# Two-layer hybrid sequence block: decayed gated mixing, then rotary attention

A Trainium2 kernel in Tile, and a series of changes to it. Each change is traced through the code, then its result is given.

Tokens lie along the free dimension, 512 latent (`TL`) and 256 context (`TC`) columns, and the 1024 features are cut into `KT` = 8 blocks of 128 partitions. Layer 0 sums squares into `pst` with a ones matmul, forms `rstd`, applies the modulation columns `modc` that `mod_quarter` computes in `R`, and keeps the result as F32R hi/lo pairs in `HL` and `HC`. `mm3` multiplies such pairs in three passes that accumulate in PSUM; the first projection loop holds its sums in three `acc` tiles, and the heads run through `scores`, `decay`, `v_proj`, `pv` and `o_z`. `ps0` and `sb0` are then released, and layer 1 runs in `sb1` and `ps1`. Tile creates the semaphores and hands out the slots by tag (`big` three, `ch` one, `tmp` five), while `after(...)` adds same-engine issue edges.

## The inputs

The reference program's inputs, by name, type and shape:

~~~text
x: float32 [1, 512, 1024]
c: float32 [1, 1024]
ctx: float32 [1, 256, 1024]
c_ctx: float32 [1024]
ada_w: float32 [2, 1024, 3072]
ada_b: float32 [2, 3072]
norm_g: float32 [2, 1024]
ml_w_in: float32 [1, 1024, 8208]
ml_gate_b: float32 [1, 4, 4]
ml_head_g: float32 [1, 2048]
ml_w_out: float32 [1, 2048, 1024]
at_w_in: float32 [1, 1024, 2560]
at_q_g: float32 [1, 64]
at_k_g: float32 [1, 64]
at_sink: float32 [1, 16]
at_w_out: float32 [1, 1024, 1024]
sc_w_in: float32 [0, 1024, 4096]
sc_conv_w: float32 [0, 3, 1024]
sc_conv_b: float32 [0, 1024]
sc_w_out: float32 [0, 1024, 1024]
hg_w_in: float32 [0, 1024, 5120]
hg_f_b: float32 [0, 2, 1024]
hg_lb: float32 [0, 2, 2, 1024]
hg_head_g: float32 [0, 1024]
hg_w_out: float32 [0, 1024, 1024]
~~~

## The kernel

This version passes the check below. Parts that the changes do not touch are left out, as marked.

~~~python
from contextlib import ExitStack
import concourse.bass as bass
import concourse.tile as tile
from concourse import mybir
from concourse.masks import make_identity
from concourse._compat import with_exitstack
F32 = mybir.dt.float32
F32R = mybir.dt.float32r
BF16 = mybir.dt.bfloat16
I32 = mybir.dt.int32
AF = mybir.ActivationFunctionType
ALU = mybir.AluOpType
AX = mybir.AxisListType
P = 128
D = 1024
KT = D // P
TL = 512
TC = 256
T = TL + TC
EPS = 1e-6
NH0 = 4
MAGIC = 196608.0
CLAMP = 30.0
NEG = -30000.0
BIG = -(2.0**100)
WARM, WARM2 = 36, 8
HEAD0 = "ooodommommommommodd"
MODS = (None, (3, 3, 2, 2), (3, 3, 2, 2), (4, 0, 0, 0))
ACTN = 2
PLAN = (
    ("q", 1, 0, 4),
    ("z", 1, 1, 5),
    ("q", 2, 7, 11),
    ("z", 2, 12, 16),
    ("q", 3, 15, 19),
    ("z", 3, 24, 24),
    ("w", 0, 10, 10),
    ("w", 1, 18, 23),
    ("w", 2, 28, 31),
    ("w", 3, 31, 31),
)
LO, LZ = ((1, 1), (0, 0)), ((0, 0), (1, 1))
LQ = ((1, 0), (1, 1), (0, 1), (0, 0))
LG = ((1, 0), (0, 1), (1, 0), (1, 0))
LW = ((1, 1), (1, 1), (1, 0), (1, 1))
RS0 = 1.34 * 2.0**62
PASSES = ((0, 0), (0, 1), (1, 0))
@with_exitstack
def hybrid_kernel(ctx: ExitStack, tc: tile.TileContext, a: dict, out: bass.AP, dbg=None):
    nc = tc.nc
    ve, se, ge, te, sy = nc.vector, nc.scalar, nc.gpsimd, nc.tensor, nc.sync
    dbg = dbg or {}
    sb = ctx.enter_context(tc.tile_pool(name="sb", bufs=1))
    dr = ctx.enter_context(tc.tile_pool(name="dr", bufs=1, space=bass.MemoryType.DRAM))
    sb0 = tc.alloc_tile_pool(name="sb0", bufs=1, reuse_waits="tile")
    ps0 = tc.alloc_tile_pool(name="ps0", bufs=1, space=bass.MemoryType.PSUM, reuse_waits="tile")
    cnt = [0]
    def mk(pool, shape, dt, tag, bufs=1, name=None):
        cnt[0] += 1
        return pool.tile(shape, dt, tag=tag, bufs=bufs, name=f"{name or tag}{cnt[0]}")
    def t_(shape, dt, tag, bufs=1):
        return mk(sb, shape, dt, tag, bufs)
    def t0(shape, dt, tag, bufs=1):
        return mk(sb0, shape, dt, tag, bufs)
    def big(name):
        return mk(ps0, [P, 1024], F32, "big", 3, name)
    def ch(name):
        return mk(ps0, [P, 1024], F32, "ch", 1, name)
    def tmp(n=T, dt=F32):
        return t0([P, n], dt, "tmp", 5)
    def f32(ap):
        return ap.bitcast(F32)
    def copy(eng, dst, src):
        if eng is se:
            se.copy(dst, src)
        else:
            eng.tensor_copy(dst, src)
    def split(src, hi, lo, he=None, le=None):
        copy(he or se, hi, src)
        return (le or ve).tensor_sub(lo, src, f32(hi))
    def tri(dst, src, d, nb):
        sgn = 1 - 2 * d
        ge.affine_select(out=dst, in_=src, pattern=[[0, nb], [sgn, P]], compare_op=ALU.is_ge,
                         fill=NEG, base=0, channel_multiplier=-sgn)
    vga, vgb = t0([P, 3072], F32, "vga"), t0([P, 3072], F32, "vgb")
# ... lines 86 to 95 left out
    def load_x(small=()):
        xs = [t_([P, 4, T], F32, n) for n in ("xa", "xb")]
        for j in range(KT):
            sy.dma_start(xs[j // 4][:, j % 4], a["xin"][:, j])
            for dst, src in small[j : j + 1]:
                sy.dma_start(dst, src)
        return xs, [xs[j // 4][:, j % 4] for j in range(KT)]
    _, x = load_x(small)
    loaded = [0]
    def ada0(c):
        r = []
        for i in range(4):
            st = stage[loaded[0] % len(stage)]
            loaded[0] += 1
            sy.dma_start(st, a["ada0"][c, i])
            r += [st[:, 0:TL], st[:, TL : 2 * TL]]
        return r
    st0 = [ada0(0)]
    ge.memset(ccol, 0.0)
    ones = t0([P, P], F32, "ones")
    ge.memset(ones, 1.0)
    zero = tmp()[:, 0:P]
    ge.memset(zero, 0.0)
    onesr = t0([P, P], F32R, "onesr")
    ve.tensor_copy(onesr, ones)
    zeror = t0([P, P], F32R, "zeror")
    ve.tensor_copy(zeror, zero)
    ident = t_([P, P], F32, "ident")
    make_identity(nc, ident)
    sel2 = t0([P, 2], F32, "sel2")
    ve.tensor_reduce(sel2, ident.rearrange("p (g r) -> p r g", g=4)[:, 0:2], axis=AX.X, op=ALU.add)
    tiny = t0([P, 1], F32, "tiny")
    ge.memset(tiny, 1e-37)
    modc = t_([P, 2, 3, KT, 2], F32, "modc")
    bp1 = t_([P, 2, KT], F32, "bp1")
    def load_w(src, le=None, he=None, raw=None):
        if raw is None:
            raw = t_([P, 1024], F32, "wraw", 2)
        sy.dma_start(raw, src)
        hi = t_([P, 1024], F32R, "whi", 3)
        lo = t_([P, 1024], F32R, "wlo", 3)
        split(raw, hi, lo, he, le)
        return [w.rearrange("p (k c) -> p k c", k=4) for w in (hi, lo)]
    def load_unit(arr, le=(0, 0)):
        return [load_w(arr[hf], (ve, ge)[le[hf]]) for hf in range(2)]
    def after(*insts):
        st = ExitStack()
        for i in insts:
            st.enter_context(tc.issue_after(getattr(i, "ins", i)))
        return st
    def mm3(outs, w, ms, first, last):
        for i, (s, m) in enumerate(PASSES):
            for o, mv in zip(outs, ms):
                te.matmul(o, w[s], mv[m], start=first and i == 0, stop=last and i == 2)
    def rsqrt(dst, v, y, w, prev=None, tiny=0.0):
        if prev is not None:
            with after(prev):
                tbl = se.preload_act_table_set("natural_log_exp_and_others")
            with after(tbl):
                se.activation(y, v, AF.Ln, bias=tiny)
        else:
            se.activation(y, v, AF.Ln)
        exp = se.activation(y, y, AF.Exp, scale=-0.5)
        ve.tensor_mul(w, y, y)
        ve.scalar_tensor_tensor(w, w, -0.5, v, ALU.mult, ALU.mult)
        return exp, ve.scalar_tensor_tensor(dst, w, 1.5, y, ALU.add, ALU.mult)
    def dots(layer, part, j, src, c2, vecs=(0, 1)):
        for v in vecs:
            junk = t0([P, 1024], BF16, "junk", 1)
            ve.tensor_tensor_reduce(
                out=junk, in0=src, in1=c2[:, v], scale=1.0, scalar=0.0,
                op0=ALU.mult, op1=ALU.add, accum_out=modc[:, layer, part, j, v : v + 1])
    def mod_quarter(R, srcs, c):
        for kk in range(2):
            for g in range(4):
                te.matmul(R[32 * g : 32 * g + 32], ccol[:, 4 * kk + g], srcs[4 * kk + g], start=kk == 0, stop=kk == 1)
        rt = tmp()[:, 0:TL]
        se.copy(rt, R)
        for q in range(4):
            te.matmul(R[:, 2 * q : 2 * q + 2], rt[:, q * P : (q + 1) * P], sel2, start=True, stop=True)
        js = slice(2 * c, 2 * c + 2)
        p4 = R[:, 0:8].rearrange("p (r j v) -> p r j v", r=2, v=2)
        ve.tensor_add(modc[:, 0, 0, js], p4[:, 0], adab[:, 0, 0, js, None].to_broadcast([P, 2, 2]))
        m = modc[:, 0, 1, js]
        ve.tensor_add(m, p4[:, 1], bp1[:, 0, js, None].to_broadcast([P, 2, 2]))
        ve.tensor_mul(m, m, ng[:, 0, js, None].to_broadcast([P, 2, 2]))
    HL = HC = None
    def hparts(k, lat=True, cx=True):
        r = []
        if lat:
            r.append((HL[:, 0, k], HL[:, 1, k]))
        if cx:
            r.append((HC[:, 0, k], HC[:, 1, k]))
        return r
    pst = ch("pstat")
    def warm(dst, n):
        for _ in range(n):
            te.matmul(dst[:, 0:TL], zeror, zeror[:, None, :].to_broadcast([P, 4, P]), start=True, stop=True)
    warm(pst, WARM)
    lastadd = []
    for js in ((0, 1, 2, 3), (4, 5), (6, 7)):
        for j in js:
            q = tmp()
            lastsq = se.activation(q, x[j], AF.Square)
            if j == 1:
                se.activation(csil, csil, AF.Silu)
                ve.tensor_copy(ccol[:, :, 0:2], csil.rearrange("p v k -> p k v"))
            if j == js[0]:
                ss = q
            else:
                with after(*lastadd):
                    lastadd = [ve.tensor_add(ss, ss, q)]
        for l, r in ((0, TL), (TL, T)):
            laststat = te.matmul(pst[:, l:r], ones, ss[:, l:r], start=(j == 3), stop=(j == 7))
    with after(*lastadd):
        ve.tensor_scalar(bp1, adab[:, :, 1], 1.0, None, op0=ALU.add)
    rstd = t0([P, T], F32, "bc0")
    v_, y_, w_ = tmp(), tmp(), tmp()
    def rs(l, r, prev=None):
        ve.tensor_scalar(v_[:, l:r], pst[:, l:r], 1.0 / D, EPS, op0=ALU.mult, op1=ALU.add)
        return rsqrt(rstd[:, l:r], v_[:, l:r], y_[:, l:r], w_[:, l:r], prev)
    rstd_exp, _ = rs(0, TL, lastsq)
    rs(TL, T)
    R = ch("R")
    mod_quarter(R[:, 0:TL], st0[0], 0)
    HL = t_([P, 2, KT, TL], F32R, "HL")
    HC = t_([P, 2, KT, TC], F32R, "HC")
    def enter(j, v, xr, hf):
        l, r = ((0, TL), (TL, T))[v]
        se.activation(hf[:, l:r], xr[:, l:r], AF.Identity,
                      scale=modc[:, 0, 1, j, v : v + 1], bias=modc[:, 0, 0, j, v : v + 1])
        dst = (HL, HC)[v]
        split(hf[:, l:r], dst[:, 0, j], dst[:, 1, j])
    wgt = t0([P, 3072], F32R, "s")
    acc = [big("pqk") for _ in range(3)]
    pbw = t0([P, 1024], F32R, "pb")
    warm(acc[0], WARM2)
    wq = [[load_w(a["w0"][0, u, 0]), None] for u in range(2)]
    st0.append(ada0(1))
    wq[0][1] = load_w(a["w0"][0, 0, 1])
    st0.append(ada0(2))
    raw = t_([P, 1024], F32, "wraw", 2)
    sy.dma_start(raw, a["w0"][0, 1, 1])
    split(raw, wgt[:, 2048:3072], pbw)
    wq[1][1] = [w.rearrange("p (k c) -> p k c", k=4) for w in (wgt[:, 2048:3072], pbw)]
    st0.append(ada0(3))
    wg = [wgt[:, i * 1024 : (i + 1) * 1024].rearrange("p (k c) -> p k c", k=KT) for i in range(2)]
    raw = t_([P, 1024], F32, "wraw", 2)
    sy.dma_start(raw, a["wg"])
    split(raw, wgt[:, 0:1024], wgt[:, 1024:2048])
    lastmm = None
    for j in range(KT):
        if j % 2 and j < KT - 1:
            c = j // 2 + 1
            with after(lastmm):
                mod_quarter(R[:, c % 2 * TL : c % 2 * TL + TL], st0[c], c)
        xr, hf = tmp(), tmp()
        ve.tensor_mul(xr, x[j], rstd)
        enter(j, 0, xr, hf)
        enter(j, 1, xr, hf)
        st, sp = j == 0, j == KT - 1
        hl, hc = hparts(j)
        wj = [[[wq[u][j // 4][m][:, j % 4, f * P : (f + 1) * P] for m in range(2)] for f in range(2)] for u in range(2)]
        for u in range(2):
            for f in range(2):
                mm3((acc[u][:, f * TL : (f + 1) * TL],), wj[u][f], [hl], st, sp)
        if j == 0:
            for u in range(2):
                te.matmul(acc[2][:, u * TL : (u + 1) * TL], zeror, zeror[:, None, :].to_broadcast([P, 4, P]),
                          start=True, stop=False)
        for u in (1, 0):
            for f in range(2):
                for i, (wi, m) in enumerate(PASSES):
                    lastmm = te.matmul(acc[2][:, u * TL + f * TC : u * TL + (f + 1) * TC], wj[u][f][wi], hc[m],
                                       start=False, stop=sp and f == 1 and i == 2)
    pg = ch("pgate")
    for j in range(KT):
        mm3((pg[:, 0:TL], pg[:, TL:T]), (wg[0][:, j], wg[1][:, j]), hparts(j), j == 0, j == KT - 1)
    c_d = dr.tile([16, P], F32, name="c_d")
    crow = t0([16, P], F32, "crow")
    qkp = t0([P, 6144], F32R, "qkp")
    qk = qkp.rearrange("p (m f t) -> p m f t", m=4, f=2)
    def evac(u, lat):
        for f in range(2):
            src = acc[u][:, f * TL : (f + 1) * TL] if lat else acc[2][:, u * TL + f * TC : u * TL + (f + 1) * TC]
            split(src, *(qk[:, 2 * u + m, f, 0:TL] if lat else qk[:, 2 * u + m, f, TL:T] for m in range(2)))
    evac(0, True)
    evac(1, False)
    evac(0, False)
    evac(1, True)
    pt = ch("pct")[0:16, 0:P]
    te.transpose(pt, csil.rearrange("p v k -> p (v k)"), ident)
    se.copy(crow, pt)
    sy.dma_start(c_d, crow)
    negM_d = dr.tile([64, T], F32, name="negM_d")
    mexp_d = dr.tile([64, T], F32, name="mexp_d")
    gcol = t0([P, 6, 8], F32, "gcol")
    ebcol = t0([P, 6, 8], F32, "ebcol")
    def gates(pg):
        rows = t0([P, 3072], F32, "vgb")
        f, i_, t2, t3 = [rows[0:64, i * T : (i + 1) * T] for i in range(4)]
        t4, f2 = tmp()[0:64], tmp()[0:64]
        se.activation(f, pg[0:64, 0:T], AF.Identity, bias=gb[0:64])
        se.activation(i_, pg[64:128, 0:T], AF.Identity, bias=gb[64:128])
        ve.tensor_scalar(t2, f, CLAMP, 0.0, op0=ALU.add, op1=ALU.min)
        ve.tensor_scalar(f, f, -CLAMP, None, op0=ALU.max)
        se.activation(f, f, AF.Exp, scale=-1.0)
        se.activation(f, f, AF.Ln, bias=1.0)
        ve.tensor_sub(f, t2, f)
        ve.tensor_scalar(t2, f, MAGIC, MAGIC, op0=ALU.add, op1=ALU.subtract)
        ve.tensor_sub(f, f, t2)
        def scan(dst, src, op):
            for r, (c0, l0) in ((slice(0, 32), (slice(TL, T), slice(0, TL))),
                                (slice(32, 64), (slice(T - 1, TL - 1, -1), slice(TL - 1, None, -1)))):
                ve.tensor_tensor_scan(dst[r, c0], src[r, c0], src[r, c0], 0.0, op0=op, op1=ALU.bypass)
                last = dst[r, T - 1 : T] if r.start == 0 else dst[r, TL : TL + 1]
                ve.tensor_tensor_scan(dst[r, l0], src[r, l0], src[r, l0], last, op0=op, op1=ALU.bypass)
        scan(t3, t2, ALU.add)
        scan(t2, f, ALU.add)
# ... lines 315 to 328 left out
        sy.dma_start(mexp_d, fa)
        for src, dst in ((f, gcol), (i_, ebcol)):
            pt = ch("pgt")
            for b in range(6):
                te.transpose(pt[:, b * 64 : (b + 1) * 64], src[:, b * P : (b + 1) * P], ident[0:64, 0:64])
            p3 = pt[:, 0:384].rearrange("p (b c) -> p b c", b=6)
            for d in range(2):
                gates.last = ve.tensor_copy(dst[:, :, 4 * d : 4 * d + 4], p3[:, :, 32 * d : 32 * d + 4])
    def proj_ft(unit, f, name):
        pb = big(name)
        for k in range(KT):
            hi, lo = unit[k // 4]
            c = slice(f * P, (f + 1) * P)
            mm3((pb[:, 0:TL], pb[:, TL:T]), (hi[:, k % 4, c], lo[:, k % 4, c]), hparts(k), k == 0, k == KT - 1)
        return pb
    def q_k(h, between):
        qkp = t0([P, 6144], F32R, "qkp")
        v = qkp.rearrange("p (m f t) -> p m f t", m=4, f=2)
        for u in range(2):
            unit = load_unit(a["w0"][h, u])
            for f in range(2):
                pb = proj_ft(unit, f, "pqk")
                if u == f == 0:
                    between()
                split(pb[:, 0:T], v[:, 2 * u, f], v[:, 2 * u + 1, f])
        return qkp, v
    def scores(v):
        s = t0([P, 3584], F32, "s")
        for b in (4, 5, 0, 1, 2, 3):
            pb = big("psc")
            ks = slice(b * P, (b + 1) * P)
            for f in range(2):
                w = (v[:, 2, f, ks], v[:, 3, f, ks])
                lat, cx = [[(v[:, 0, f, l:r], v[:, 1, f, l:r])] for l, r in ((0, TL), (TL, T))]
                if b < 4:
                    mm3((pb[:, 0:TL],), w, lat, f == 0, f == 1)
                else:
                    mm3((pb[:, 0:TL], pb[:, TL:T]), w, lat + cx, f == 0, f == 1)
            o, n = (b * TL, TL) if b < 4 else (2048 + (b - 4) * T, T)
            scores.last = se.mul(s[:, o : o + n], pb[:, 0:n], 0.0625)
        return s
    def decay(h, s, qkp):
# ... lines 371 to 374 left out
        def col(t, b, d):
            return t[:, b, 4 * d + h : 4 * d + h + 1]
        def rows(d):
            nM[d] = t0([P, T], F32, f"bc{d}")
            sy.dma_start(nM[d], negM_d[32 * d + h : 32 * d + h + 1].partition_broadcast(P))
            nD[d] = tmp()
            tri(nD[d].rearrange("p (b t) -> p b t", t=P), nM[d].rearrange("p (b t) -> p b t", t=P), d, 6)
        def ebl(d, b, *ranges):
            e = tmp()
            l, r = b * P, (b + 1) * P
            se.activation(e[:, l:r], nD[d][:, l:r], AF.Exp, bias=col(gcol, b, d))
            for lo, hi in ranges:
                se.activation(e[:, lo:hi], nM[d][:, lo:hi], AF.Exp, bias=col(gcol, b, d))
            return e
        def mul(dst, e, d, b, s_ap):
            ve.scalar_tensor_tensor(dst, e, col(ebcol, b, d), s_ap, ALU.mult, ALU.mult)
        def den_split(acc):
            hl = [tmp(T, F32R), tmp(T, F32R)]
            split(acc, hl[0], hl[1])
            return hl
        def floor(d):
            f = t0([P, T], F32, f"bc{d}")
            sy.dma_start(f, mexp_d[32 * d + h : 32 * d + h + 1].partition_broadcast(P))
            return f
        def den_mm(hl, floor, den):
            pd = ch("pden")
            for i in range(2):
                for lo, hi in ((0, TL), (TL, T)):
                    te.matmul(pd[:, lo:hi], onesr, hl[i][:, lo:hi], start=(i == 0), stop=(i == 1))
            t = tmp()
            se.activation(t, pd[:, 0:T], AF.Abs)
            ve.tensor_max(den, t, floor)
            return den
        rows(1)
        acc = tmp()
        e = ebl(1, 4, (0, TL))
        mul(B4, e[:, 0:640], 1, 4, S4[:, 0:640])
# ... lines 412 to 414 left out
        mul(B5[:, TL:640], e[:, 640:T], 1, 5, S5[:, 640:T])
        ge.tensor_add(acc[:, 0:TL], B4[:, 0:TL], B5[:, 0:TL])
        ge.tensor_add(acc[:, TL:640], B4[:, TL:640], S5[:, TL:640])
        ge.tensor_copy(acc[:, 640:T], B5[:, TL:640])
        for b in range(4):
            sj = s[:, b * TL : (b + 1) * TL]
# ... lines 421 to 423 left out
            if b:
                mul(sj[:, 0:l], e[:, 0:l], 1, b, sj[:, 0:l])
                ge.tensor_add(acc[:, 0:l], acc[:, 0:l], sj[:, 0:l])
        ge.tensor_add(acc[:, 0:TL], acc[:, 0:TL], pbt[:, 0:TL])
        hl = den_split(acc)
        fl = floor(1)
        yield
        db = den_mm(hl, fl, t0([P, T], F32, "rowt"))
        rows(0)
        acc = tmp()
        e = ebl(0, 4, (0, TL), (640, T))
        mul(S4, e, 0, 4, S4)
        e = ebl(0, 5, (0, TL))
        mul(S5[:, 0:TL], e[:, 0:TL], 0, 5, S5[:, 0:TL])
        mul(S5[:, 640:T], e[:, 640:T], 0, 5, S5[:, 640:T])
        ge.tensor_add(acc[:, 0:TL], S4[:, 0:TL], S5[:, 0:TL])
        ge.tensor_copy(acc[:, TL:640], S4[:, TL:640])
        ge.tensor_add(acc[:, 640:T], S4[:, 640:T], S5[:, 640:T])
        for b in range(4):
            sj = s[:, b * TL : (b + 1) * TL]
            l, r = b * P, (b + 1) * P
            e = ebl(0, b, *([(r, TL)] if b < 3 else []))
            mul(sj[:, l:TL], e[:, l:TL], 0, b, sj[:, l:TL])
            ge.tensor_add(acc[:, l:TL], acc[:, l:TL], sj[:, l:TL])
        hl = den_split(acc)
        fl = floor(0)
        yield
        df = den_mm(hl, fl, fl)
        ve.reciprocal(df, df)
        ve.tensor_mul(df, df, db)
# ... lines 454 to 469 left out
        for b in (4, 5, 0, 1, 2, 3):
            o, n = (b * TL, TL) if b < 4 else (2048 + (b - 4) * T, T)
            hi, lo = qkp[:, o : o + n], plo[b]
            split(s[:, o : o + n], hi, lo)
            pl[b] = (hi, lo)
        yield pl, db
    def v_proj(h, vv):
        def load(c):
            w = load_w(a["w0"][h, 2 + c // 2, c % 2])
            return [m.rearrange("p a b -> p (a b)").rearrange("p (k e) -> p k e", k=2) for m in w]
        ws = [load(0), load(1)]
        yield
        pbs = [big("pv") for _ in range(3)]
        acc = [pbs[n // 2][:, TL * (n % 2) : TL * (n % 2) + TL] for n in range(6)]
        for c in range(4):
            w = ws[c]
            for n in range(6):
                for k in (2 * c, 2 * c + 1):
                    hk = [(HL[:, m, k, n * P : (n + 1) * P] if n < 4 else HC[:, m, k, (n - 4) * P : (n - 3) * P])
                          for m in range(2)]
                    mm3((acc[n],), hk, [(w[0][:, k % 2], w[1][:, k % 2])], k == 0, k == KT - 1)
                if c == 3:
                    split(acc[n], vv[0][:, n], vv[1][:, n])
                if c == 0 and n == 1:
                    yield
            if c < 2:
                ws.append(load(c + 2))
            yield
    def pv(vv, pl, db, s):
        H = s[:, 0 : 4 * T].rearrange("p (e t) -> p e t", e=4)
        ss = tmp()
        for e in range(4):
            pb = big("ppv")
            ec = slice(e * P, (e + 1) * P)
            for n, b in enumerate((4, 5, 0, 1, 2, 3)):
                hi, lo = pl[b]
                for i, (v, m) in enumerate(((0, hi), (0, lo), (1, hi))):
                    te.matmul(pb[:, 0:TL], vv[v][:, b, ec], m[:, 0:TL], start=(n == 0 and i == 0), stop=(n == 5 and i == 2))
                    if b >= 4:
                        te.matmul(pb[:, TL:T], vv[v][:, b, ec], m[:, TL:T], start=(n == 0 and i == 0), stop=(n == 1 and i == 2))
            se.copy(H[:, e], pb[:, 0:T])
            if e == 0:
                se.activation(ss, pb[:, 0:T], AF.Square)
            else:
                sq = tmp()
                lastsq = se.activation(sq, pb[:, 0:T], AF.Square)
                (ge if e < 3 else ve).tensor_add(ss, ss, sq)
        hl = [tmp(T, F32R), tmp(T, F32R)]
        split(ss, hl[0], hl[1])
        return H, (H, hl, lastsq, db)
    def normalise(H, hl, lastsq, db):
        pb = ch("pss")
        for i in range(2):
            for lo, hi in ((0, TL), (TL, T)):
                te.matmul(pb[:, lo:hi], onesr, hl[i][:, lo:hi], start=(i == 0), stop=(i == 1))
        v = tmp()
        ve.scalar_tensor_tensor(v, pb[:, 0:T], 1.0 / 512, db, ALU.mult, ALU.add)
        r = t0([P, T], F32, "bc0")
        rsqrt(r, v, tmp(), tmp(), lastsq, tiny)
        for e in range(4):
            (ge if e % 2 else ve).tensor_mul(H[:, e], H[:, e], r)
    def o_z(h, finish, pre=None, between=None):
# ... lines 532 to 537 left out
        for half in range(2):
            uo = load_unit(a["w0"][h, 4 + 2 * half], (0, 0) if h else LO[half])
            so = []
            for f in range(2):
                pb = proj_ft(uo, f, "po")
                if half == f == 0 and between:
                    between()
                t = so_t[f]
                se.activation(t, pb[:, 0:T], AF.Tanh, scale=0.5)
                so.append(t)
                if pre:
                    pre(2 * half + f, t)
                if not h:
                    yield
            if h:
                yield
            uz = load_unit(a["w0"][h, 5 + 2 * half], (0, 0) if h else LZ[half])
            for f in range(2):
                e = 2 * half + f
                pb = proj_ft(uz, f, "pz")
                t = tmp() if h else xb[:, 2 + f]
                for l, r in [(TL, T), (0, TL)] if h == 3 and e == 3 else [(0, T)]:
                    se.activation(t[:, l:r], pb[:, l:r], AF.Tanh, scale=0.5)
                    ve.scalar_tensor_tensor(t[:, l:r], t[:, l:r], 1.0, pb[:, l:r], ALU.add, ALU.mult)
                    finish(e, t, so[f], l, r)
                if not h:
                    yield
            if h:
                yield
    def w_out(h, g, parts, done=None, ws=None):
        for u in range(4):
            hi, lo = ws[u] if ws else load_w(a["wo0"][h, u], ge)
            for f in range(2):
                dt = 2 * u + f
                pb = big("pwo")
                c = slice(f * P, (f + 1) * P)
                for e in range(4):
                    mm3([pb[:, l:r] for _, l, r in parts], (hi[:, e, c], lo[:, e, c]),
                        [(g[0][:, e, l:r], g[1][:, e, l:r]) for _, l, r in parts], e == 0, e == 3)
                for v, l, r in parts:
# ... lines 578 to 582 left out
    LAT, CTX = (0, 0, TL), (1, TL, T)
    def run(gen):
        for _ in gen:
            pass
# ... lines 587 to 591 left out
    def mods_at(rows, slots):
        nonlocal c2, stage
        c2 = rows.rearrange("p (v k) -> p v k", v=2)
        sy.dma_start(rows, c_d.rearrange("r k -> (r k)").partition_broadcast(P))
        stage = slots
    def mods(n):
        for _ in range(min(n, len(todo))):
            layer, part, j, nv = todo.pop(0)
            st = stage.pop(0)
            stage.append(st)
            sy.dma_start(st, a["ada"][layer, j, :, part])
            dots(layer, part, j, st, c2, range(nv))
    def mods_fix(*what):
        for layer, part, nv in what:
            m = modc[:, layer, part, :, 0:nv]
            b = (bp1[:, layer] if part == 1 else adab[:, layer, part])[:, :, None].to_broadcast([P, KT, nv])
            ve.tensor_add(m, m, b)
            if part == 1:
                ve.tensor_mul(m, m, ng[:, layer, :, None].to_broadcast([P, KT, nv]))
# ... lines 611 to 613 left out
    def keep(e, t, so, l, r):
        ve.scalar_tensor_tensor(xa[:, e], so, 1.0, t, ALU.add, ALU.mult)
# ... lines 616 to 618 left out
    next(dec)
    first = [gates.last, scores.last]
    for what in HEAD0:
        if what == "o":
# ... lines 623 to 625 left out
        else:
            with after(*first):
                mods(1)
            first = []
    vgb = t0([P, 3072], F32R, "vgb")
    vv = [t_([P, 6, 512], F32R, "xb"), vgb.rearrange("p (t e) -> p t e", t=6)]
    run(v_proj(0, vv))
    H, norm = pv(vv, *pl, s)
    def gate0():
        nonlocal g, xs, x
        normalise(*norm)
        g = [m.rearrange("p (e t) -> p e t", e=4) for m in (t0([P, 3072], F32R, "vga"), vgb)]
        for e in range(4):
            t = tmp()
            ve.scalar_tensor_tensor(t, xa[:, e], hg[:, e : e + 1], H[:, e], ALU.mult, ALU.mult)
            split(t, g[0][:, e], g[1][:, e])
        xs, x = load_x()
        mods_fix((0, 2, 2))
    for h in range(1, NH0):
# ... lines 645 to 665 left out
        def pre(e, so, H=H):
            ve.scalar_tensor_tensor(so, so, 1.0, H[:, e], ALU.add, ALU.mult)
        def gated(e, t, so, l, r, g=g, h=h):
            t = t[:, l:r]
            ve.scalar_tensor_tensor(t, t, hg[:, 4 * h + e : 4 * h + e + 1], so[:, l:r], ALU.mult, ALU.mult)
            split(t, g[0][:, e, l:r], g[1][:, e, l:r])
        rows = t0([P, 6144], F32, "qkp")
        mods_at(rows[:, 0:2048], [rows[:, 1024 * i : 1024 * i + 1024] for i in range(2, 6)])
# ... lines 674 to 676 left out
    def sums(part, ss):
        _, l, r = part
        def done(dt):
            if dt == 0:
                se.activation(ss, x[0][:, l:r], AF.Square)
            else:
                sq = tmp()[:, 0 : r - l]
                done.last = se.activation(sq, x[dt][:, l:r], AF.Square)
                ve.tensor_add(ss, ss, sq)
        return done
    def norm1(part, ss, h1, prev, pb, ones, scratch):
        v, l, r = part
        te.matmul(pb, ones, ss, start=True, stop=True)
        w = scratch()
        ve.tensor_scalar(w, pb, 1.0 / D, EPS, op0=ALU.mult, op1=ALU.add)
        rsqrt(ss, w, scratch(), scratch(), prev)
        for j in range(KT):
            xr = scratch()
            ve.tensor_mul(xr, x[j][:, l:r], ss)
            se.activation(xr, xr, AF.Identity, scale=modc[:, 1, 1, j, v : v + 1], bias=modc[:, 1, 0, j, v : v + 1])
            split(xr, h1[:, 0, j], h1[:, 1, j], se, ge if l != TC or j % 2 else ve)
    ss1 = [t0([P, TC], F32, "bc0"), t0([P, TC], F32, "bc1"), xs[1][:, 0, TL:T]]
    w3a, w3s = t0([P, 6, 4, 256], F32R, "qkp"), t0([P, 3584], F32R, "s")
    w3b = w3s[:, 0:2048].rearrange("p (m k c) -> p m k c", m=2, k=4)
    ws = []
    for u in range(4):
        hi, lo = (w3a[:, 2 * u], w3a[:, 2 * u + 1]) if u < 3 else (w3b[:, 0], w3b[:, 1])
        raw = t_([P, 1024], F32, "wraw", 2)
        sy.dma_start(raw, a["wo0"][3, u])
        split(raw.rearrange("p (k c) -> p k c", k=4), hi, lo)
        ws.append((hi, lo))
    kunit = load_unit(a["w1"][0])
    vunit = [load_w(a["w1"][1, 0])]
# ... lines 710 to 712 left out
    vh = [pbt[:, 0:1024], w3s[:, 2048:3072]]
    split(raw, *vh)
    vunit.append([m.rearrange("p (k c) -> p k c", k=4) for m in vh])
    HC, HL = t_([P, 2, KT, TC], F32R, "HC"), t_([P, 2, KT, TL], F32R, "HL")
    norms = []
    for part, ss, h1 in zip((CTX, (0, 0, TC), (0, TC, TL)), ss1, (HC, HL[:, :, :, 0:TC], HL[:, :, :, TC:TL])):
        sums_p = sums(part, ss)
        run(w_out(3, g, (part,), sums_p, ws))
        norms.append((part, ss, h1, sums_p.last))
        if len(norms) < 3:
            norm1(*norms[-1], ch("pstat")[:, 0:TC], ones, lambda: tmp()[:, 0:TC])
    ps0.release()
    sb0.release()
    sb1 = tc.alloc_tile_pool(name="sb1", bufs=1, reuse_waits="tile")
    ps1 = tc.alloc_tile_pool(name="ps1", bufs=1, space=bass.MemoryType.PSUM, reuse_waits="tile")
    def t1(shape, dt, tag, bufs=1):
        return mk(sb1, shape, dt, tag, bufs)
    def tmp1(dt=F32):
        return t1([P, TL], dt, "tmp1", 4)
    def bank(name, tag="b1", bufs=2):
        return mk(ps1, [P, 512], F32, tag, bufs, name)
    sy.dma_start(xs[0][:, :, TL:T], a["cs"])
    cos, sin = xs[0][:, 0:2, TL:T], xs[0][:, 2:4, TL:T]
    def two(ap):
        return ap.rearrange("p (a b) -> p a b", a=2)
# ... lines 738 to 756 left out
    def proj1(unit, h, dsts):
        for k in range(KT):
            w = unit[k // 4]
            for f, dst in enumerate(dsts):
                c = slice(f * P, (f + 1) * P)
                mm3((dst,), (w[0][:, k % 4, c], w[1][:, k % 4, c]), [(h[:, 0, k], h[:, 1, k])], k == 0, k == KT - 1)
    def heads4(unit, cx, g0, en, steps=1, slots=None):
        n = TC if cx else TL
# ... lines 765 to 778 left out
    def rope(qa, qb, en):
        t, u = tmp1(), tmp1()
        en.tensor_mul(two(u), two(qb), sin)
        en.tensor_mul(two(t), two(qa), sin)
        en.tensor_mul(two(qa), two(qa), cos)
        en.tensor_mul(two(qb), two(qb), cos)
        ve.tensor_sub(qa, qa, u)
        ve.tensor_add(qb, qb, t)
    def regroup(qa, qb, n):
        hl = dr.tile([2, 64, 4, n], F32, name=f"hl{cnt[0]}")
        for o, q in enumerate((qa, qb)):
            hi, lo = tmp1(F32R)[:, 0:n], q.bitcast(F32R)
            split(q, hi, lo)
            for m, src in enumerate((hi, lo)):
                sy.dma_start(hl[m, 32 * o : 32 * o + 32].rearrange("q i t -> (q i) t"), f32(src))
        return hl
    KH = t1([P, 4, T], F32R, "KH")
    KL = t1([P, 4, T], F32R, "KL")
    V = t1([P, 6, 4, P], F32R, "V")
    def keys(unit, part):
# ... lines 799 to 802 left out
        pn = bank("Lss", "po", 1)[:, 0:n]
        te.matmul(pn, bd, s0, start=True, stop=True)
        v_, y, w = tmp1()[:, 0:n], tmp1()[:, 0:n], tmp1()[:, 0:n]
        ve.tensor_scalar(v_, pn, 1.0 / 64, EPS, op0=ALU.mult, op1=ALU.add)
# ... lines 807 to 809 left out
        if v == 0:
            rope(qa, qb, ve)
        hl = regroup(qa, qb, n)
        for m, dst in ((1, KL), (0, KH)):
            for p in (0, 64):
                ge.dma_start(dst[p : p + 64, :, l:r], hl[m])
        yield
    def values(unit, blocks):
        for b in blocks:
            pv_ = bank("Lv", "T", 2)[:, 0:256]
            for k in range(KT):
                hk = [(HL[:, m, k, b * P : (b + 1) * P] if b < 4 else HC[:, m, k, (b - 4) * P : (b - 3) * P])
                      for m in range(2)]
                w = unit[k // 4]
                mm3((pv_,), hk, [(w[0][:, k % 4], w[1][:, k % 4])], k == 0, k == KT - 1)
            p3 = pv_.rearrange("p (g e) -> p g e", g=4)
            split(p3, V[:, b, :, 0:64], V[:, b, :, 64:128])
    def queries(g, slots=None):
        unit = load_unit(a["w1"][2 + 2 * g], LQ[g])
# ... lines 829 to 831 left out
        for n in range(4):
            te.matmul(pn[:, 4 * n : 4 * n + 4], s0[:, n * P : (n + 1) * P], bd[:, 0:4], start=True, stop=True)
        nrm = t1([P, 3, 16], F32, "nrm", 2)
        v, y, w = nrm[:, 0], nrm[:, 1], nrm[:, 2]
# ... lines 836 to 842 left out
        rope(qa, qb, ve)
        hl = regroup(qa, qb, TL)
        Q = t1([P, 4, TL], F32R, "Q", 2)
        for m in range(2):
            ge.dma_start(Q[64 * m : 64 * m + 64], hl[m])
        yield Q, y
    ones1 = t1([P, P], F32, "ones1")
# ... lines 850 to 874 left out
    def prob():
        i = prn[0] % 8
        prn[0] += 1
        return prow[:, i] if i < 6 else prow2[:, i - 6]
    def gate_z(g):
        unit = load_unit(a["w1"][3 + 2 * g], LG[g])
        sz = xs[1][:, :, TL:T] if g % 2 else szt
        for f in range(2):
            pz = bank("Lz")
            proj1([(m[:, :, f * P : (f + 1) * P], o[:, :, f * P : (f + 1) * P]) for m, o in unit], HL, (pz,))
            t = sz[:, 2 * f : 2 * f + 2]
            se.activation(t, two(pz), AF.Tanh, scale=0.5)
            ve.scalar_tensor_tensor(t, t, 1.0, two(pz), ALU.add, ALU.mult)
            yield sz
    def span(n):
        return max(n - 1, 0), min(n + 1, 3)
# ... lines 891 to 958 left out
    def w_out1(g, G):
        for u in range(2):
            w = [m.rearrange("p a b -> p (a b)").rearrange("p (e c) -> p e c", e=2) for m in load_w(a["wo1"][g, u], (ve, ge)[LW[g][u]])]
            for f in range(4):
                dt = 4 * u + f
                pb = bank("Lwo")
                c = slice(f * P, (f + 1) * P)
                for e in range(2):
                    mm3((pb,), (w[0][:, e, c], w[1][:, e, c]), [(G[:, 0, e], G[:, 1, e])], e == 0, e == 1)
                ve.scalar_tensor_tensor(x[dt][:, 0:TL], pb, modc[:, 1, 2, dt, 0:1], x[dt][:, 0:TL], ALU.mult, ALU.add)
            yield
# ... lines 970 to 988 left out
    LASTS = ((3, 1), (3, 3))
# ... lines 990 to 1023 left out
def layout(inp):
    import numpy as np
    d = {}
    C = np.ascontiguousarray
# ... lines 1028 to 1036 left out
    def unit(w):
        return w.reshape(2, 4, P, 256).transpose(0, 2, 1, 3).reshape(2, P, 1024)
# ... lines 1039 to 1057 left out
    def pick(c0, g):
        cols = [c0 + 64 * (4 * g + i) + idx[o] for o in range(2) for i in range(4)]
        cols = np.array(cols).reshape(2, 4, 32).transpose(0, 2, 1)
        return unit(w[:, cols.reshape(-1)])
# ... lines 1062 to 1068 left out
    d["bd"] = np.tile(np.eye(4, dtype=np.float32), (32, 32))
# ... lines 1070 to 1075 left out
def kernel(**inputs):
# ... lines 1077 to 1081 left out
    aps = {k: nc.dram_tensor(k, v.shape, mybir.dt.from_np(v.dtype), kind="ExternalInput").ap() for k, v in arrays.items()}
    o = nc.dram_tensor("out_0_dram", (KT, P, TL), F32, kind="ExternalOutput").ap()
# ... lines 1084 to 1089 left out
~~~

## The check

Each version is built for the chip and then run in the instruction-level simulator with its race detector on. The run must end, and the outputs must be finite and agree with the reference within bounds. A version can fail by a data race (a PSUM bank conflict among them), a semaphore race, a deadlock, NaN or inf, wrong values, a read of memory that it has not written, or a refusal by the build. The simulator fills memory that was never written with NaN and refuses most reads of bytes that still belong to an earlier tile. Tile gives a tile its slot at its first write; tiles of one tag take their slots in the order in which the code first writes them, while other ready work may be reordered; a deadlock over slots is found when the kernel is built.

## Change 1, to the kernel above

This one passes the check and is taken as given; some later changes start from it.

~~~diff
--- before.py
+++ after.py
@@ -23,7 +23,7 @@
 CLAMP = 30.0
 NEG = -30000.0
 BIG = -(2.0**100)
-WARM, WARM2 = 36, 8
+WARM, WARM2 = 36, 16
 HEAD0 = "ooodommommommommodd"
 MODS = (None, (3, 3, 2, 2), (3, 3, 2, 2), (4, 0, 0, 0))
 ACTN = 2
~~~

## Change 2, on top of change 1

~~~diff
--- before.py
+++ after.py
@@ -146,7 +146,8 @@
     def mm3(outs, w, ms, first, last):
         for i, (s, m) in enumerate(PASSES):
             for o, mv in zip(outs, ms):
-                te.matmul(o, w[s], mv[m], start=first and i == 0, stop=last and i == 2)
+                mm = te.matmul(o, w[s], mv[m], start=first and i == 0, stop=last and i == 2)
+        return mm
     def rsqrt(dst, v, y, w, prev=None, tiny=0.0):
         if prev is not None:
             with after(prev):
@@ -165,20 +166,23 @@
             ve.tensor_tensor_reduce(
                 out=junk, in0=src, in1=c2[:, v], scale=1.0, scalar=0.0,
                 op0=ALU.mult, op1=ALU.add, accum_out=modc[:, layer, part, j, v : v + 1])
-    def mod_quarter(R, srcs, c):
+    def mod_rows(R, srcs):
         for kk in range(2):
             for g in range(4):
                 te.matmul(R[32 * g : 32 * g + 32], ccol[:, 4 * kk + g], srcs[4 * kk + g], start=kk == 0, stop=kk == 1)
         rt = tmp()[:, 0:TL]
         se.copy(rt, R)
+        return rt
+    def mod_cols(R, rt, c):
         for q in range(4):
-            te.matmul(R[:, 2 * q : 2 * q + 2], rt[:, q * P : (q + 1) * P], sel2, start=True, stop=True)
+            mm = te.matmul(R[:, 2 * q : 2 * q + 2], rt[:, q * P : (q + 1) * P], sel2, start=True, stop=True)
         js = slice(2 * c, 2 * c + 2)
         p4 = R[:, 0:8].rearrange("p (r j v) -> p r j v", r=2, v=2)
         ve.tensor_add(modc[:, 0, 0, js], p4[:, 0], adab[:, 0, 0, js, None].to_broadcast([P, 2, 2]))
         m = modc[:, 0, 1, js]
         ve.tensor_add(m, p4[:, 1], bp1[:, 0, js, None].to_broadcast([P, 2, 2]))
         ve.tensor_mul(m, m, ng[:, 0, js, None].to_broadcast([P, 2, 2]))
+        return mm
     HL = HC = None
     def hparts(k, lat=True, cx=True):
         r = []
@@ -193,7 +197,7 @@
             te.matmul(dst[:, 0:TL], zeror, zeror[:, None, :].to_broadcast([P, 4, P]), start=True, stop=True)
     warm(pst, WARM)
     lastadd = []
-    for js in ((0, 1, 2, 3), (4, 5), (6, 7)):
+    for js in ((0, 1, 2, 3), (4, 5, 6, 7)):
         for j in js:
             q = tmp()
             lastsq = se.activation(q, x[j], AF.Square)
@@ -214,10 +218,13 @@
     def rs(l, r, prev=None):
         ve.tensor_scalar(v_[:, l:r], pst[:, l:r], 1.0 / D, EPS, op0=ALU.mult, op1=ALU.add)
         return rsqrt(rstd[:, l:r], v_[:, l:r], y_[:, l:r], w_[:, l:r], prev)
+    R = ch("R")
+    R = [R[:, 0:TL], R[:, TL : 2 * TL]]
+    rt = mod_rows(R[0], st0[0])
     rstd_exp, _ = rs(0, TL, lastsq)
-    rs(TL, T)
-    R = ch("R")
-    mod_quarter(R[:, 0:TL], st0[0], 0)
+    xr_0, hf_0 = tmp(), t0([P, T], F32, "rowt")
+    xr0 = ve.tensor_mul(xr_0[:, 0:TL], x[0][:, 0:TL], rstd[:, 0:TL])
+    cols0 = mod_cols(R[0], rt, 0)
     HL = t_([P, 2, KT, TL], F32R, "HL")
     HC = t_([P, 2, KT, TC], F32R, "HC")
     def enter(j, v, xr, hf):
@@ -229,7 +236,8 @@
     wgt = t0([P, 3072], F32R, "s")
     acc = [big("pqk") for _ in range(3)]
     pbw = t0([P, 1024], F32R, "pb")
-    warm(acc[0], WARM2)
+    with after(cols0):
+        warm(acc[0], WARM2)
     wq = [[load_w(a["w0"][0, u, 0]), None] for u in range(2)]
     st0.append(ada0(1))
     wq[0][1] = load_w(a["w0"][0, 0, 1])
@@ -248,17 +256,21 @@
         if j % 2 and j < KT - 1:
             c = j // 2 + 1
             with after(lastmm):
-                mod_quarter(R[:, c % 2 * TL : c % 2 * TL + TL], st0[c], c)
-        xr, hf = tmp(), tmp()
-        ve.tensor_mul(xr, x[j], rstd)
-        enter(j, 0, xr, hf)
-        enter(j, 1, xr, hf)
+                rt = mod_rows(R[c % 2], st0[c])
+        if j:
+            xr, hf = tmp(), tmp()
+            ve.tensor_mul(xr, x[j], rstd)
+            enter(j, 0, xr, hf)
+            enter(j, 1, xr, hf)
         st, sp = j == 0, j == KT - 1
         hl, hc = hparts(j)
         wj = [[[wq[u][j // 4][m][:, j % 4, f * P : (f + 1) * P] for m in range(2)] for f in range(2)] for u in range(2)]
         for u in range(2):
             for f in range(2):
-                mm3((acc[u][:, f * TL : (f + 1) * TL],), wj[u][f], [hl], st, sp)
+                lastmm = mm3((acc[u][:, f * TL : (f + 1) * TL],), wj[u][f], [hl], st, sp)
+            if not u and j % 2 and j < KT - 1:
+                with after(lastmm):
+                    mod_cols(R[c % 2], rt, c)
         if j == 0:
             for u in range(2):
                 te.matmul(acc[2][:, u * TL : (u + 1) * TL], zeror, zeror[:, None, :].to_broadcast([P, 4, P]),
~~~

The change splits `mod_quarter` into `mod_rows` and `mod_cols`, merges two statistics groups, starts the first quarter in `R` ahead of `rs(0, TL, lastsq)`, drops `rs(TL, T)`, and guards the loop's `enter` calls with `if j:`. Two things are to be checked: whether `R` can get the `ch` slot of `pst` given the write order of `rt` and `v_`, and whether `rstd`, `HL` and `HC` are fully written before being read.

`ch` has one slot, and `pst` holds it from its first `warm` matmul until `ve.tensor_scalar(v_[:, l:r], pst[:, l:r], ...)` in `rs(0, TL, lastsq)` has read it. The first matmul of `mod_rows(R[0], st0[0])` is the first write of `R`, so it waits for that read. The read writes `v_`, a `tmp` tile. `v_` is created earlier, but a slot is given at the first write, and in the code `se.copy(rt, R)` now writes `rt`, also `tmp`, ahead of `v_`.

The circle closes. `R` waits for the one `ch` slot of `pst`; `pst` waits for the `tensor_scalar`; that write of `v_` stands behind the first write of `rt`; `rt` waits for the matmuls into `R`. Five `tmp` slots do not help, because order blocks, not number. The projection loop behind it never frees its weights.

`rstd[:, TL:T]` has lost its writer, `rs(TL, T)`, and `if j:` leaves `HL` and `HC` without block 0. Those reads of unwritten memory are a second fault, but the slot deadlock is found while the kernel is built, before anything is read.

Verdict: it deadlocks.

Result: the version deadlocked.

~~~text
DeadlockException: Deadlock detected!
Tile R35_185 (needed by I-186, InstMatmult from kernel.py::172) is waiting for a slot of tag 'ch' of pool 'ps0' (bufs=1); all of that tag's slots are held by pstat22_115.
Tile vga92_775 (needed by I-1111, InstDMACopy from kernel.py::614) is waiting for a slot of tag 'vga' of pool 'sb0' (bufs=1); all of that tag's slots are held by vga1_66.
Tile whi110_831 (needed by I-833, InstTensorCopy from kernel.py::75) is waiting for a slot of tag 'whi' of pool 'sb' (bufs=3); all of that tag's slots are held by whi47_238, whi50_244, whi53_254.
Tile wraw117_941 (needed by I-942, InstDMACopy from kernel.py::134) is waiting for a slot of tag 'wraw' of pool 'sb' (bufs=2); all of that tag's slots are held by wraw109_829, wraw112_835.
[cut]
~~~

## Change 3, on top of change 1

~~~diff
--- before.py
+++ after.py
@@ -146,7 +146,8 @@
     def mm3(outs, w, ms, first, last):
         for i, (s, m) in enumerate(PASSES):
             for o, mv in zip(outs, ms):
-                te.matmul(o, w[s], mv[m], start=first and i == 0, stop=last and i == 2)
+                mm = te.matmul(o, w[s], mv[m], start=first and i == 0, stop=last and i == 2)
+        return mm
     def rsqrt(dst, v, y, w, prev=None, tiny=0.0):
         if prev is not None:
             with after(prev):
@@ -165,20 +166,23 @@
             ve.tensor_tensor_reduce(
                 out=junk, in0=src, in1=c2[:, v], scale=1.0, scalar=0.0,
                 op0=ALU.mult, op1=ALU.add, accum_out=modc[:, layer, part, j, v : v + 1])
-    def mod_quarter(R, srcs, c):
+    def mod_rows(R, srcs):
         for kk in range(2):
             for g in range(4):
                 te.matmul(R[32 * g : 32 * g + 32], ccol[:, 4 * kk + g], srcs[4 * kk + g], start=kk == 0, stop=kk == 1)
         rt = tmp()[:, 0:TL]
         se.copy(rt, R)
+        return rt
+    def mod_cols(R, rt, c):
         for q in range(4):
-            te.matmul(R[:, 2 * q : 2 * q + 2], rt[:, q * P : (q + 1) * P], sel2, start=True, stop=True)
+            mm = te.matmul(R[:, 2 * q : 2 * q + 2], rt[:, q * P : (q + 1) * P], sel2, start=True, stop=True)
         js = slice(2 * c, 2 * c + 2)
         p4 = R[:, 0:8].rearrange("p (r j v) -> p r j v", r=2, v=2)
         ve.tensor_add(modc[:, 0, 0, js], p4[:, 0], adab[:, 0, 0, js, None].to_broadcast([P, 2, 2]))
         m = modc[:, 0, 1, js]
         ve.tensor_add(m, p4[:, 1], bp1[:, 0, js, None].to_broadcast([P, 2, 2]))
         ve.tensor_mul(m, m, ng[:, 0, js, None].to_broadcast([P, 2, 2]))
+        return mm
     HL = HC = None
     def hparts(k, lat=True, cx=True):
         r = []
@@ -193,7 +197,7 @@
             te.matmul(dst[:, 0:TL], zeror, zeror[:, None, :].to_broadcast([P, 4, P]), start=True, stop=True)
     warm(pst, WARM)
     lastadd = []
-    for js in ((0, 1, 2, 3), (4, 5), (6, 7)):
+    for js in ((0, 1, 2, 3), (4, 5, 6, 7)):
         for j in js:
             q = tmp()
             lastsq = se.activation(q, x[j], AF.Square)
@@ -214,10 +218,12 @@
     def rs(l, r, prev=None):
         ve.tensor_scalar(v_[:, l:r], pst[:, l:r], 1.0 / D, EPS, op0=ALU.mult, op1=ALU.add)
         return rsqrt(rstd[:, l:r], v_[:, l:r], y_[:, l:r], w_[:, l:r], prev)
+    R0 = big("R0")[:, 0:TL]
+    rt = mod_rows(R0, st0[0])
     rstd_exp, _ = rs(0, TL, lastsq)
-    rs(TL, T)
-    R = ch("R")
-    mod_quarter(R[:, 0:TL], st0[0], 0)
+    xr_0, hf_0 = tmp(), t0([P, T], F32, "rowt")
+    xr0 = ve.tensor_mul(xr_0[:, 0:TL], x[0][:, 0:TL], rstd[:, 0:TL])
+    cols0 = mod_cols(R0, rt, 0)
     HL = t_([P, 2, KT, TL], F32R, "HL")
     HC = t_([P, 2, KT, TC], F32R, "HC")
     def enter(j, v, xr, hf):
@@ -229,7 +235,10 @@
     wgt = t0([P, 3072], F32R, "s")
     acc = [big("pqk") for _ in range(3)]
     pbw = t0([P, 1024], F32R, "pb")
-    warm(acc[0], WARM2)
+    with after(cols0):
+        warm(acc[0], WARM2)
+    R = ch("R")
+    R = [R[:, 0:TL], R[:, TL : 2 * TL]]
     wq = [[load_w(a["w0"][0, u, 0]), None] for u in range(2)]
     st0.append(ada0(1))
     wq[0][1] = load_w(a["w0"][0, 0, 1])
@@ -248,17 +257,21 @@
         if j % 2 and j < KT - 1:
             c = j // 2 + 1
             with after(lastmm):
-                mod_quarter(R[:, c % 2 * TL : c % 2 * TL + TL], st0[c], c)
-        xr, hf = tmp(), tmp()
-        ve.tensor_mul(xr, x[j], rstd)
-        enter(j, 0, xr, hf)
-        enter(j, 1, xr, hf)
+                rt = mod_rows(R[c % 2], st0[c])
+        if j:
+            xr, hf = tmp(), tmp()
+            ve.tensor_mul(xr, x[j], rstd)
+            enter(j, 0, xr, hf)
+            enter(j, 1, xr, hf)
         st, sp = j == 0, j == KT - 1
         hl, hc = hparts(j)
         wj = [[[wq[u][j // 4][m][:, j % 4, f * P : (f + 1) * P] for m in range(2)] for f in range(2)] for u in range(2)]
         for u in range(2):
             for f in range(2):
-                mm3((acc[u][:, f * TL : (f + 1) * TL],), wj[u][f], [hl], st, sp)
+                lastmm = mm3((acc[u][:, f * TL : (f + 1) * TL],), wj[u][f], [hl], st, sp)
+            if not u and j % 2 and j < KT - 1:
+                with after(lastmm):
+                    mod_cols(R[c % 2], rt, c)
         if j == 0:
             for u in range(2):
                 te.matmul(acc[2][:, u * TL : (u + 1) * TL], zeror, zeror[:, None, :].to_broadcast([P, 4, P]),
~~~

The change splits `mod_quarter` into `mod_rows` and `mod_cols`, merges two statistics groups, puts the first quarter in `R0` from `big`, drops `rs(TL, T)`, and guards the loop's `enter` calls with `if j:`. Two things are to be checked: whether `R0` frees its `big` slot in time for the three `acc` tiles, and whether every part of `rstd`, `HL` and `HC` that is read has been written.

`big` has three slots, first written in the order `R0`, `acc[0]`, `acc[1]`, `acc[2]`, so `acc[2]` waits for `R0`. The accessors of `R0` are the eight `mod_rows` matmuls, `se.copy(rt, R)`, the four `mod_cols` matmuls and two `ve.tensor_add`. None touches an `acc` tile, so `R0` is released and the slots close no circle. `rt` no longer needs the `ch` slot of `pst` either.

`enter` is the only printed writer of `HL` and `HC` in this loop, and `if j:` calls it for `j` = 1 to 7. No call for block 0 stands ahead of the loop: `xr_0` is filled in its first 512 columns and then used by nothing, and `hf_0` is never written. At `j == 0`, `hparts(j)` still hands out `HL[:, 0, 0]`, and the first pass of `mm3` into `acc[0]` reads it as moving operand. Those bytes were never written.

`rstd[:, TL:T]` lacks a writer too, since `rs(TL, T)` is gone. Its first reader is `ve.tensor_mul(xr, x[j], rstd)` at `j == 1`. That `xr` is scheduled behind the `tmp` tile `rt` of `mod_rows(R[c % 2], st0[c])`, whose matmuls stand under `after(lastmm)` behind block 0, so `HL` is likely read first.

Verdict: it reads memory that it has not written, or goes out of bounds.

Result: the version read memory that it had not written, or went out of bounds.

~~~text
RuntimeError: Attempt to read data for sbuf tensor HL39_213 (id: 41) accessed memory that's uninitialized
~~~

## Change 4, to the kernel above

This one passes the check and is taken as given; later changes start from it.

~~~diff
--- before.py
+++ after.py
@@ -146,7 +146,8 @@
     def mm3(outs, w, ms, first, last):
         for i, (s, m) in enumerate(PASSES):
             for o, mv in zip(outs, ms):
-                te.matmul(o, w[s], mv[m], start=first and i == 0, stop=last and i == 2)
+                mm = te.matmul(o, w[s], mv[m], start=first and i == 0, stop=last and i == 2)
+        return mm
     def rsqrt(dst, v, y, w, prev=None, tiny=0.0):
         if prev is not None:
             with after(prev):
~~~

## Change 5, on top of change 4

~~~diff
--- before.py
+++ after.py
@@ -23,7 +23,7 @@
 CLAMP = 30.0
 NEG = -30000.0
 BIG = -(2.0**100)
-WARM, WARM2 = 36, 8
+WARM, WARM2 = 36, 16
 HEAD0 = "ooodommommommommodd"
 MODS = (None, (3, 3, 2, 2), (3, 3, 2, 2), (4, 0, 0, 0))
 ACTN = 2
@@ -166,20 +166,23 @@
             ve.tensor_tensor_reduce(
                 out=junk, in0=src, in1=c2[:, v], scale=1.0, scalar=0.0,
                 op0=ALU.mult, op1=ALU.add, accum_out=modc[:, layer, part, j, v : v + 1])
-    def mod_quarter(R, srcs, c):
+    def mod_rows(R, srcs):
         for kk in range(2):
             for g in range(4):
                 te.matmul(R[32 * g : 32 * g + 32], ccol[:, 4 * kk + g], srcs[4 * kk + g], start=kk == 0, stop=kk == 1)
         rt = tmp()[:, 0:TL]
         se.copy(rt, R)
+        return rt
+    def mod_cols(R, rt, c):
         for q in range(4):
-            te.matmul(R[:, 2 * q : 2 * q + 2], rt[:, q * P : (q + 1) * P], sel2, start=True, stop=True)
+            mm = te.matmul(R[:, 2 * q : 2 * q + 2], rt[:, q * P : (q + 1) * P], sel2, start=True, stop=True)
         js = slice(2 * c, 2 * c + 2)
         p4 = R[:, 0:8].rearrange("p (r j v) -> p r j v", r=2, v=2)
         ve.tensor_add(modc[:, 0, 0, js], p4[:, 0], adab[:, 0, 0, js, None].to_broadcast([P, 2, 2]))
         m = modc[:, 0, 1, js]
         ve.tensor_add(m, p4[:, 1], bp1[:, 0, js, None].to_broadcast([P, 2, 2]))
         ve.tensor_mul(m, m, ng[:, 0, js, None].to_broadcast([P, 2, 2]))
+        return mm
     HL = HC = None
     def hparts(k, lat=True, cx=True):
         r = []
@@ -194,7 +197,7 @@
             te.matmul(dst[:, 0:TL], zeror, zeror[:, None, :].to_broadcast([P, 4, P]), start=True, stop=True)
     warm(pst, WARM)
     lastadd = []
-    for js in ((0, 1, 2, 3), (4, 5), (6, 7)):
+    for js in ((0, 1, 2, 3), (4, 5, 6, 7)):
         for j in js:
             q = tmp()
             lastsq = se.activation(q, x[j], AF.Square)
@@ -215,10 +218,13 @@
     def rs(l, r, prev=None):
         ve.tensor_scalar(v_[:, l:r], pst[:, l:r], 1.0 / D, EPS, op0=ALU.mult, op1=ALU.add)
         return rsqrt(rstd[:, l:r], v_[:, l:r], y_[:, l:r], w_[:, l:r], prev)
+    R = ch("R")
+    R = [R[:, 0:TL], R[:, TL : 2 * TL]]
+    rt = mod_rows(R[0], st0[0])
     rstd_exp, _ = rs(0, TL, lastsq)
-    rs(TL, T)
-    R = ch("R")
-    mod_quarter(R[:, 0:TL], st0[0], 0)
+    xr_0, hf_0 = tmp(), t0([P, T], F32, "rowt")
+    xr0 = ve.tensor_mul(xr_0[:, 0:TL], x[0][:, 0:TL], rstd[:, 0:TL])
+    cols0 = mod_cols(R[0], rt, 0)
     HL = t_([P, 2, KT, TL], F32R, "HL")
     HC = t_([P, 2, KT, TC], F32R, "HC")
     def enter(j, v, xr, hf):
@@ -226,11 +232,19 @@
         se.activation(hf[:, l:r], xr[:, l:r], AF.Identity,
                       scale=modc[:, 0, 1, j, v : v + 1], bias=modc[:, 0, 0, j, v : v + 1])
         dst = (HL, HC)[v]
-        split(hf[:, l:r], dst[:, 0, j], dst[:, 1, j])
+        hi = se.copy(dst[:, 0, j], hf[:, l:r])
+        ve.tensor_sub(dst[:, 1, j], hf[:, l:r], f32(dst[:, 0, j]))
+        return hi
+    hi_0 = enter(0, 0, xr_0, hf_0)
+    with after(xr0, hi_0):
+        rs(TL, T)
+        ve.tensor_mul(xr_0[:, TL:T], x[0][:, TL:T], rstd[:, TL:T])
+        enter(0, 1, xr_0, hf_0)
     wgt = t0([P, 3072], F32R, "s")
     acc = [big("pqk") for _ in range(3)]
     pbw = t0([P, 1024], F32R, "pb")
-    warm(acc[0], WARM2)
+    with after(cols0):
+        warm(acc[0], WARM2)
     wq = [[load_w(a["w0"][0, u, 0]), None] for u in range(2)]
     st0.append(ada0(1))
     wq[0][1] = load_w(a["w0"][0, 0, 1])
@@ -249,17 +263,21 @@
         if j % 2 and j < KT - 1:
             c = j // 2 + 1
             with after(lastmm):
-                mod_quarter(R[:, c % 2 * TL : c % 2 * TL + TL], st0[c], c)
-        xr, hf = tmp(), tmp()
-        ve.tensor_mul(xr, x[j], rstd)
-        enter(j, 0, xr, hf)
-        enter(j, 1, xr, hf)
+                rt = mod_rows(R[c % 2], st0[c])
+        if j:
+            xr, hf = tmp(), tmp()
+            ve.tensor_mul(xr, x[j], rstd)
+            enter(j, 0, xr, hf)
+            enter(j, 1, xr, hf)
         st, sp = j == 0, j == KT - 1
         hl, hc = hparts(j)
         wj = [[[wq[u][j // 4][m][:, j % 4, f * P : (f + 1) * P] for m in range(2)] for f in range(2)] for u in range(2)]
         for u in range(2):
             for f in range(2):
-                mm3((acc[u][:, f * TL : (f + 1) * TL],), wj[u][f], [hl], st, sp)
+                lastmm = mm3((acc[u][:, f * TL : (f + 1) * TL],), wj[u][f], [hl], st, sp)
+            if not u and j % 2 and j < KT - 1:
+                with after(lastmm):
+                    mod_cols(R[c % 2], rt, c)
         if j == 0:
             for u in range(2):
                 te.matmul(acc[2][:, u * TL : (u + 1) * TL], zeror, zeror[:, None, :].to_broadcast([P, 4, P]),
~~~

The change splits `mod_quarter` into `mod_rows` and `mod_cols`, starts the first quarter in `R` before `rs(0, TL, lastsq)`, hoists both `j == 0` `enter` calls ahead of the loop, and sets `WARM2` to 16. Two things are to be checked: whether `R` can get the `ch` slot of `pst` given the write order of `rt` and `v_`, and whether the `after(xr0, hi_0)` edges agree with the data dependencies.

`pst` occupies the only slot of tag `ch`, and it has two readers on VectorE: the `ve.tensor_scalar` of `rs(0, TL, lastsq)` and that of `rs(TL, T)`. `R` first needs the slot at the matmuls of `mod_rows(R[0], st0[0])`, which the code places before both. `mod_rows` ends with `se.copy(rt, R)`, the first write of `rt`, a `tmp` tile; the first reader of `pst` makes the first write of `v_`, the next `tmp` tile in code order. So `v_` cannot be written before `rt`. `rt` needs `R`, `R` needs the slot of `pst`, `pst` needs its reader to run, and that reader writes `v_`. The circle is closed although `tmp` has five slots.

`xr0` is the VectorE product into `xr_0[:, 0:TL]`, and `hi_0` is the ScalarE copy into `HL[:, 0, 0]`. `after(xr0, hi_0)` holds back VectorE work behind the one and ScalarE work behind the other. Both were traced earlier, and neither reads `rstd[:, TL:T]`, so the edges agree with the data. They free nothing: the second reader of `pst` now follows `xr0`, which needs `rstd[:, 0:TL]` and through it `v_`. The build ends in a deadlock with `R` waiting for `ch`.

Verdict: it deadlocks.

Result: the version deadlocked.

~~~text
DeadlockException: Deadlock detected!
Tile R35_185 (needed by I-186, InstMatmult from kernel.py::172) is waiting for a slot of tag 'ch' of pool 'ps0' (bufs=1); all of that tag's slots are held by pstat22_115.
Tile vga92_788 (needed by I-1124, InstDMACopy from kernel.py::621) is waiting for a slot of tag 'vga' of pool 'sb0' (bufs=1); all of that tag's slots are held by vga1_66.
Tile whi110_844 (needed by I-846, InstTensorCopy from kernel.py::75) is waiting for a slot of tag 'whi' of pool 'sb' (bufs=3); all of that tag's slots are held by whi47_251, whi50_257, whi53_267.
Tile wraw117_954 (needed by I-955, InstDMACopy from kernel.py::134) is waiting for a slot of tag 'wraw' of pool 'sb' (bufs=2); all of that tag's slots are held by wraw109_842, wraw112_848.
[cut]
~~~

## Change 6, on top of change 4

~~~diff
--- before.py
+++ after.py
@@ -23,7 +23,7 @@
 CLAMP = 30.0
 NEG = -30000.0
 BIG = -(2.0**100)
-WARM, WARM2 = 36, 8
+WARM, WARM2 = 36, 16
 HEAD0 = "ooodommommommommodd"
 MODS = (None, (3, 3, 2, 2), (3, 3, 2, 2), (4, 0, 0, 0))
 ACTN = 2
@@ -166,20 +166,23 @@
             ve.tensor_tensor_reduce(
                 out=junk, in0=src, in1=c2[:, v], scale=1.0, scalar=0.0,
                 op0=ALU.mult, op1=ALU.add, accum_out=modc[:, layer, part, j, v : v + 1])
-    def mod_quarter(R, srcs, c):
+    def mod_rows(R, srcs):
         for kk in range(2):
             for g in range(4):
                 te.matmul(R[32 * g : 32 * g + 32], ccol[:, 4 * kk + g], srcs[4 * kk + g], start=kk == 0, stop=kk == 1)
         rt = tmp()[:, 0:TL]
         se.copy(rt, R)
+        return rt
+    def mod_cols(R, rt, c):
         for q in range(4):
-            te.matmul(R[:, 2 * q : 2 * q + 2], rt[:, q * P : (q + 1) * P], sel2, start=True, stop=True)
+            mm = te.matmul(R[:, 2 * q : 2 * q + 2], rt[:, q * P : (q + 1) * P], sel2, start=True, stop=True)
         js = slice(2 * c, 2 * c + 2)
         p4 = R[:, 0:8].rearrange("p (r j v) -> p r j v", r=2, v=2)
         ve.tensor_add(modc[:, 0, 0, js], p4[:, 0], adab[:, 0, 0, js, None].to_broadcast([P, 2, 2]))
         m = modc[:, 0, 1, js]
         ve.tensor_add(m, p4[:, 1], bp1[:, 0, js, None].to_broadcast([P, 2, 2]))
         ve.tensor_mul(m, m, ng[:, 0, js, None].to_broadcast([P, 2, 2]))
+        return mm
     HL = HC = None
     def hparts(k, lat=True, cx=True):
         r = []
@@ -194,7 +197,7 @@
             te.matmul(dst[:, 0:TL], zeror, zeror[:, None, :].to_broadcast([P, 4, P]), start=True, stop=True)
     warm(pst, WARM)
     lastadd = []
-    for js in ((0, 1, 2, 3), (4, 5), (6, 7)):
+    for js in ((0, 1, 2, 3), (4, 5, 6, 7)):
         for j in js:
             q = tmp()
             lastsq = se.activation(q, x[j], AF.Square)
@@ -215,10 +218,12 @@
     def rs(l, r, prev=None):
         ve.tensor_scalar(v_[:, l:r], pst[:, l:r], 1.0 / D, EPS, op0=ALU.mult, op1=ALU.add)
         return rsqrt(rstd[:, l:r], v_[:, l:r], y_[:, l:r], w_[:, l:r], prev)
+    R0 = big("R0")[:, 0:TL]
+    rt = mod_rows(R0, st0[0])
     rstd_exp, _ = rs(0, TL, lastsq)
-    rs(TL, T)
-    R = ch("R")
-    mod_quarter(R[:, 0:TL], st0[0], 0)
+    xr_0, hf_0 = tmp(), t0([P, T], F32, "rowt")
+    xr0 = ve.tensor_mul(xr_0[:, 0:TL], x[0][:, 0:TL], rstd[:, 0:TL])
+    cols0 = mod_cols(R0, rt, 0)
     HL = t_([P, 2, KT, TL], F32R, "HL")
     HC = t_([P, 2, KT, TC], F32R, "HC")
     def enter(j, v, xr, hf):
@@ -226,11 +231,21 @@
         se.activation(hf[:, l:r], xr[:, l:r], AF.Identity,
                       scale=modc[:, 0, 1, j, v : v + 1], bias=modc[:, 0, 0, j, v : v + 1])
         dst = (HL, HC)[v]
-        split(hf[:, l:r], dst[:, 0, j], dst[:, 1, j])
+        hi = se.copy(dst[:, 0, j], hf[:, l:r])
+        ve.tensor_sub(dst[:, 1, j], hf[:, l:r], f32(dst[:, 0, j]))
+        return hi
+    hi_0 = enter(0, 0, xr_0, hf_0)
+    with after(xr0, hi_0):
+        rs(TL, T)
+        ve.tensor_mul(xr_0[:, TL:T], x[0][:, TL:T], rstd[:, TL:T])
+        enter(0, 1, xr_0, hf_0)
     wgt = t0([P, 3072], F32R, "s")
     acc = [big("pqk") for _ in range(3)]
     pbw = t0([P, 1024], F32R, "pb")
-    warm(acc[0], WARM2)
+    with after(cols0):
+        warm(acc[0], WARM2)
+    R = ch("R")
+    R = [R[:, 0:TL], R[:, TL : 2 * TL]]
     wq = [[load_w(a["w0"][0, u, 0]), None] for u in range(2)]
     st0.append(ada0(1))
     wq[0][1] = load_w(a["w0"][0, 0, 1])
@@ -249,17 +264,21 @@
         if j % 2 and j < KT - 1:
             c = j // 2 + 1
             with after(lastmm):
-                mod_quarter(R[:, c % 2 * TL : c % 2 * TL + TL], st0[c], c)
-        xr, hf = tmp(), tmp()
-        ve.tensor_mul(xr, x[j], rstd)
-        enter(j, 0, xr, hf)
-        enter(j, 1, xr, hf)
+                rt = mod_rows(R[c % 2], st0[c])
+        if j:
+            xr, hf = tmp(), tmp()
+            ve.tensor_mul(xr, x[j], rstd)
+            enter(j, 0, xr, hf)
+            enter(j, 1, xr, hf)
         st, sp = j == 0, j == KT - 1
         hl, hc = hparts(j)
         wj = [[[wq[u][j // 4][m][:, j % 4, f * P : (f + 1) * P] for m in range(2)] for f in range(2)] for u in range(2)]
         for u in range(2):
             for f in range(2):
-                mm3((acc[u][:, f * TL : (f + 1) * TL],), wj[u][f], [hl], st, sp)
+                lastmm = mm3((acc[u][:, f * TL : (f + 1) * TL],), wj[u][f], [hl], st, sp)
+            if not u and j % 2 and j < KT - 1:
+                with after(lastmm):
+                    mod_cols(R[c % 2], rt, c)
         if j == 0:
             for u in range(2):
                 te.matmul(acc[2][:, u * TL : (u + 1) * TL], zeror, zeror[:, None, :].to_broadcast([P, 4, P]),
~~~

The change splits `mod_quarter` into `mod_rows` and `mod_cols`, puts the first quarter in `R0` from `big`, hoists both `j == 0` `enter` calls ahead of the loop, and sets `WARM2` to 16. Two things are to be checked: whether `R0` and the three `acc` tiles can share the three `big` slots, and whether `rt`, `v_`, `y_`, `w_` and `xr_0` fit the five `tmp` slots in write order.

`big` has three slots, and its first writes stand in the order `R0`, `acc[0]` (by `warm`), `acc[1]`, `acc[2]`. The first three take the slots; `acc[2]` needs the release of `R0`. `R0` is touched by eight `mod_rows` matmuls, `se.copy(rt, R)`, four `mod_cols` matmuls and two `ve.tensor_add`, none of which reads an `acc` tile. `after(cols0)` only sends `warm` behind the last of those matmuls. So `R0` frees its slot and `acc[2]` follows.

`rt`, `v_`, `y_`, `w_` and `xr_0` are first written in that order, five tiles for five `tmp` slots; `hf_0` has tag `rowt`. The slots of the squares come free through the adds and the `pst` matmuls, which wait for none of the five. `rt` needs `R0`, not the `ch` slot, so it is written while `pst` is held, and `v_` is then written from `pst`.

The block under `after(xr0, hi_0)` follows instructions traced before it. It reads `pst[:, TL:T]`, completes `rstd` and fills block 0 of `HC`, as `enter(0, 0, xr_0, hf_0)` filled that of `HL`. `R` is first written at `j == 1`, after both `pst` readers in code, and neither of them needs `R`.

Verdict: it passes the check.

Result: the version passed the check.
